# A change to a kernel

A Trainium2 kernel in raw Bass. Each change is traced through the code before it is run; then its result is given, and at the end why.

## The inputs

From the reference program:

~~~python
D_MODEL = 1024
BATCH = 1
SEQ = 1024
DEPTH = 2
N_MIXERS = 2
N_ATTN_LAYERS = (DEPTH + 1) // 2
N_MLSTM_LAYERS = DEPTH // 2
ATTN_HEADS = 16
ATTN_HEAD_DIM = D_MODEL // ATTN_HEADS
DILATION_PATTERNS = ((128, 1), (512, 4), (2048, 16))
N_GROUPS = len(DILATION_PATTERNS)
ATTN_GROUP_WIDTH = ATTN_HEADS * ATTN_HEAD_DIM
ATTN_IN_WIDTH = 3 * N_GROUPS * ATTN_GROUP_WIDTH
REL_BUCKETS = 32
REL_MAX_DISTANCE = 2048
MLSTM_HEADS = 4
MLSTM_V_DIM = D_MODEL // MLSTM_HEADS
MLSTM_QK_DIM = MLSTM_V_DIM // 2
MLSTM_CHUNK = 64
CONV_WIDTH = 4
MLSTM_QK_WIDTH = 2 * MLSTM_HEADS * MLSTM_QK_DIM
MLSTM_VW = MLSTM_HEADS * MLSTM_V_DIM
MLSTM_IN_WIDTH = MLSTM_QK_WIDTH + MLSTM_VW + D_MODEL + 2 * MLSTM_HEADS
D_FF = 4 * D_MODEL
EPS = 1e-6
kernel_name = "hybrid_dilated_attn_mlstm_trunk"
_drawn_inputs = setup_inputs
def setup_inputs(seed: int = 0) -> dict:
    key = jax.random.key(seed)
    ks = jax.random.split(key, 20)
    f32 = jnp.float32
    res_scale = (2.0 * DEPTH) ** -0.5
    nrm = lambda k, shape, sc: jax.random.normal(k, shape, f32) * sc
    f_bias = jnp.linspace(3.0, 6.0, MLSTM_HEADS, dtype=f32)
    gate_bias = jnp.concatenate([
        nrm(ks[9], (N_MLSTM_LAYERS, MLSTM_HEADS), 0.1),
        f_bias[None] + nrm(ks[10], (N_MLSTM_LAYERS, MLSTM_HEADS), 0.1)], axis=-1)
    return {
        "x": nrm(ks[0], (BATCH, SEQ, D_MODEL), 1.0),
        "mixer_norm": 1.0 + nrm(ks[1], (DEPTH, D_MODEL), 0.02),
        "mlp_norm": 1.0 + nrm(ks[2], (DEPTH, D_MODEL), 0.02),
        "rel_bias": nrm(ks[3], (REL_BUCKETS, N_GROUPS, ATTN_HEADS), 0.5),
        "attn_w_in": nrm(ks[4], (N_ATTN_LAYERS, D_MODEL, ATTN_IN_WIDTH), D_MODEL ** -0.5),
        "attn_q_gain": 1.0 + nrm(ks[5], (N_ATTN_LAYERS, N_GROUPS, ATTN_HEAD_DIM), 0.02),
        "attn_k_gain": 1.0 + nrm(ks[6], (N_ATTN_LAYERS, N_GROUPS, ATTN_HEAD_DIM), 0.02),
        "attn_w_out": nrm(ks[7], (N_ATTN_LAYERS, ATTN_GROUP_WIDTH, D_MODEL), ATTN_GROUP_WIDTH ** -0.5 * res_scale),
        "mlstm_w_in": nrm(ks[8], (N_MLSTM_LAYERS, D_MODEL, MLSTM_IN_WIDTH), D_MODEL ** -0.5),
        "mlstm_gate_bias": gate_bias,
        "mlstm_conv_w": nrm(ks[11], (N_MLSTM_LAYERS, CONV_WIDTH, MLSTM_QK_WIDTH), CONV_WIDTH ** -0.5),
        "mlstm_conv_b": nrm(ks[12], (N_MLSTM_LAYERS, MLSTM_QK_WIDTH), 0.02),
        "mlstm_out_gain": 1.0 + nrm(ks[13], (N_MLSTM_LAYERS, MLSTM_HEADS, MLSTM_V_DIM), 0.02),
        "mlstm_w_out": nrm(ks[14], (N_MLSTM_LAYERS, MLSTM_VW, D_MODEL), MLSTM_VW ** -0.5 * res_scale),
        "mlp_w_in": nrm(ks[15], (DEPTH, D_MODEL, D_FF), D_MODEL ** -0.5),
        "mlp_w_out": nrm(ks[16], (DEPTH, D_FF, D_MODEL), D_FF ** -0.5 * res_scale),
    }
def setup_inputs(seed=0):
    import zlib
    import numpy as np
    out = dict(_drawn_inputs(seed))
    spreads = {}
    factors = {'mixer_norm': 7.587,
     'mlp_norm': 3.364,
     'attn_q_gain': 8.0,
     'attn_k_gain': 8.0,
     'mlstm_conv_b': 200.0,
     'mlstm_out_gain': 186.36}
    for name, (base, spread) in spreads.items():
        noise = np.random.default_rng([zlib.crc32(name.encode()), seed]).standard_normal(out[name].shape)
        drawn = base * np.exp(spread * noise) if base else spread * noise
        out[name] = __import__('jax').numpy.asarray(drawn.astype(out[name].dtype))
    for name, factor in factors.items():
        out[name] = (out[name] * factor).astype(out[name].dtype)
    return out
~~~

## The kernel

This version passes the check below. Parts that the changes do not touch are left out, as marked.

~~~python
import math
from contextlib import ExitStack, contextmanager
import numpy as np
import concourse.bass as bass
from concourse import mybir
F32 = mybir.dt.float32
F32R = mybir.dt.float32r
ALU = mybir.AluOpType
ACT = mybir.ActivationFunctionType
AX = mybir.AxisListType
P = 128
DM = 1024
SEQ = 1024
KT = DM // P
TT = SEQ // P
HALF = 512
# ... lines 17 to 19 left out
HEADS = 16
HD = DM // HEADS
PAIRS = HEADS // 2
SECTIONS = PAIRS * NG
# ... lines 24 to 33 left out
def bias_onehot():
    out = np.zeros((NG, REL_BUCKETS + 1, BIAS_LEN), np.float32)
    exact = REL_BUCKETS // 2
    for g, (window, dilation) in enumerate(GROUPS):
        band = window // dilation
        for x in range(BIAS_LEN):
            step = x - (P - 1)
# ... lines 41 to 48 left out
def split_matmul(pe, out, a_hi, a_lo, b_hi, b_lo, first, last):
    pe.matmul(out, a_hi, b_hi, start=first, stop=False)
    pe.matmul(out, a_hi, b_lo, start=False, stop=False)
    return pe.matmul(out, a_lo, b_hi, start=False, stop=last)
def perm_view(ap, g, width):
    if g == 0:
        return ap
    return ap.rearrange("p (i r) -> p r i", r=GROUPS[g][1])
def perm_dest(buf, g, t0, width):
    if g == 0:
        return buf[:, t0:t0 + width]
    d = GROUPS[g][1]
    if g == 1:
        n, i0 = t0 // HALF, (t0 % HALF) // d
        return buf.rearrange("p (r n i) -> p r n i", r=d, n=2)[:, :, n, i0:i0 + width // d]
    return buf.rearrange("p (r i) -> p r i", r=d)[:, :, t0 // d:(t0 + width) // d]
# ... lines 65 to 77 left out
def phase_semaphores(nc, prefix, earlier=()):
    made = list(earlier)
    def sem(name):
        made.append(nc.alloc_semaphore(name=prefix + name))
        return made[-1]
    yield sem
# ... lines 84 to 92 stand in the diff
EARLY = KT // 2
PROJECTED = 2 * EARLY
class AttentionBuffers:
# ... lines 96 to 102 left out
    def below_x(self, nc, ctx):
        sb = lambda n, s, d=F32: ctx.enter_context(nc.sbuf_tensor(n, s, d, side="right"))
        self.w1 = sb("w1_hi", [P, KT, W3], F32R), sb("w1_lo", [P, KT, W3], F32R)
        self.raw = sb("raw", [P, 4, W3])
        self.sq = sb("sq", [P, 2 * P])
        self.v_out = sb("v_out", [P, 2, P])
# ... lines 109 to 116 left out
        self.stream = WeightStream(nc, ctx, self.sem_of(nc), "first", [w_out[n] for n in range(KT)])
# ... lines 118 to 140 left out
def attention_phase(nc, ones, ident, buffers, first, banks, total, norm_gain, hT_hi, hT_lo, x_dram, x_rows, rel_bias, onehot, wqkv,
                    q_gain, k_gain, bias_dram, yT_dram):
    with ExitStack() as ctx:
        sb = lambda n, s, d=F32: ctx.enter_context(nc.sbuf_tensor(n, s, d))
        sem = ctx.enter_context(phase_semaphores(nc, "at_"))
        raw, sq, v_out = buffers.raw, buffers.sq, buffers.v_out
        w_hi, w_lo = (buffers.w0[0], buffers.w1[0]), (buffers.w0[1], buffers.w1[1])
        qk_hi = sb("qk_hi", [P, 2, 2, SEQ], F32R)
        qk_lo = sb("qk_lo", [P, 2, 2, SEQ], F32R)
# ... lines 150 to 153 left out
        qkn = sb("qkn", [P, 2, 2 * P])
# ... lines 155 to 161 left out
        stat = sb("stat", [P, 2, 4 * TT])
        neg_max = sb("neg_max", [P, 2, 2 * TT])
        gains = sb("gains", [P, 2, NG])
# ... lines 165 to 168 left out
        minus_half = sb("minus_half", [P, TT])
        norm_g = sb("norm_g", [P, KT])
        mean = sb("mean", [P, TT])
        eps_mean = sb("eps_mean", [P, TT])
        r_col = sb("r_col", [P, TT])
# ... lines 174 to 176 left out
        x_tiles = [b[:, i, :] for b in (buffers.v_raw, o_g0, w_bc) for i in range(2)]
        x_tiles += [buffers.o_g2[:, 0, :], prob[:].rearrange("p a h k -> p (a h k)")]
        row_tiles = [total[:]] + [shared[i][:].rearrange("p g x -> p (g x)")[:, 0:SEQ] for i in range(2)] + x_tiles[0:5]
        x_sum = sb("x_sum", [P, TT])
# ... lines 181 to 183 left out
        grown = sb("grown", [64, NG, 2, 16])
        part = sb("part", [64, NG, 2, 16])
# ... lines 186 to 192 stand in the diff
        raw_in = [sem(f"raw_in{i}") for i in range(4)]
        gains_in = sem("gains_in")
        bias_in = [sem(f"bias_in{g}") for g in range(NG)]
        w_hi_done, w_lo_done = sem("w_hi_done"), sem("w_lo_done")
        qk_mm, turned = sem("qk_mm"), sem("turned")
        scored, p_turned, pv_done = sem("scored"), sem("p_turned"), sem("pv_done")
        squared, reduced, rs_done, qkn_done = sem("squared"), sem("reduced"), sem("rs_done"), sem("qkn_done")
        var_done = sem("var_done")
        turn_hi, turn_lo = sem("turn_hi"), sem("turn_lo")
        v_kept, v_stored, v_in = sem("v_kept"), [sem(f"v_stored{i}") for i in range(2)], [sem(f"v_in{i}") for i in range(2)]
# ... lines 203 to 210 left out
        set_done, half_set = sem("set_done"), sem("half_set")
        x_in, norm_in = [sem(f"x_in{k}") for k in range(KT)], sem("norm_in")
        h_hi_done, h_lo_done = sem("h_hi_done"), sem("h_lo_done")
        rows_in = [sem(f"rows_in{t}") for t in range(TT)]
        summed, mean_done, root_done = sem("summed"), sem("mean_done"), sem("root_done")
        rel_in, hot_in, filled, zeroed, unit_set = sem("rel_in"), sem("hot_in"), sem("filled"), sem("zeroed"), sem("unit_set")
# ... lines 217 to 247 left out
        def unit_scores(h, g, u):
            if g == 2:
                return ps_s[h][:, P * (u % 4):P * (u % 4 + 1)]
            c0 = 2 * P * (u % 2)
            return ps_s[h][:, c0 + (0 if has_prev(g, u) else P):c0 + 2 * P]
        @block.sync
        def _(sp):
            sp.dma_start(norm_g[:], norm_gain).then_inc(norm_in, 16)
            def rows_of(t):
                sp.dma_start(row_tiles[t], x_rows[t * P:(t + 1) * P, :]).then_inc(rows_in[t], 16)
            for n in range(TT):
                sp.dma_start(x_tiles[n], x_dram[n * P:(n + 1) * P, :]).then_inc(x_in[n], 16)
                if n < 4:
                    sp.dma_start(raw[:, n], wqkv[n]).then_inc(raw_in[n], 16)
# ... lines 262 to 271 stand in the diff
            sp.dma_start(gains[0:HD, 1, :], k_gain).then_inc(gains_in, 16)
            sp.dma_start(gains[HD:P, 1, :], k_gain).then_inc(gains_in, 16)
            for n in range(TT, TT + 4):
                sp.wait_ge(w_lo_done, n - 3)
                sp.dma_start(raw[:, n % 4], wqkv[n]).then_inc(raw_in[n % 4], 16)
            sp.dma_start(rel[0:REL_BUCKETS, :], rel_bias.rearrange("b g h -> b (g h)")).then_inc(rel_in, 16)
            sp.wait_ge(summed, TT)
            sp.dma_start(hot, onehot.rearrange("g b x -> b g x")).then_inc(hot_in, 16)
            def step(st, j):
                N = st
                T = TT * N + j
                if 1 <= T <= TT * SECTIONS:
# ... lines 284 to 287 left out
                    sp.wait_ge(v_kept, T)
                    sp.dma_start(v_dram[sec % 2, t * P:(t + 1) * P, :], v_out[:, t % 2, :]).then_inc(v_stored[t % 2], 16)
                    if t % 4 == 3:
                        if sec == 0:
                            sp.wait_ge(h_lo_done, KT)
                            sp.wait_ge(summed, TT)
                        if sec >= 2:
                            sp.wait_ge(v_lo_done, TT * (sec - 1))
                        for slot in range(2):
                            sp.wait_ge(v_stored[slot], 16 * (T // 2))
                        for dest, src in unit_order(sec, t // 4):
                            sp.dma_start(dest, src).then_inc(v_in[t // 4], 16)
# ... lines 300 to 309 stand in the diff
                    if st >= NG:
                        sp.wait_ge(neg_done, TT * N - 2 * TT)
# ... lines 312 to 365 left out
                if st == SECTIONS and j == 1:
# ... lines 367 to 372 left out
                    for k in range(KT):
                        sp.dma_start(first.xT[:, k, :], first.x_dram[k * P:(k + 1) * P, :]).then_inc(x_kept, 16)
                    sp.dma_start(first.gain[:, 0, :], first.mlp_gain).then_inc(gain_in, 16)
                    sp.dma_start(first.gain[:, 1, :], first.mixer_gain).then_inc(gain_in, 16)
                if st == LAST_SUPER and j == 1:
                    first.load(sp, 4)
                    first.load(sp, 5)
            run_supersteps(step)
# ... lines 381 to 383 left out
        def _(pe):
            def step(st, j):
                N = st
                T = TT * N + j
                U = T - TT
                par = st % 2
# ... lines 390 to 401 stand in the diff
                        mm = split_matmul(pe, ps_qk[j % 2][:, 0:W3],
                                          hT_hi[:, k, j * P:(j + 1) * P], hT_lo[:, k, j * P:(j + 1) * P],
                                          w_hi[par][:, k, :], w_lo[par][:, k, :], k == 0, k == KT - 1)
                    if ks[-1] == KT - 1:
                        mm.then_inc(qk_mm, 1)
                def turn_tiles():
                    rows = j == 1 and 2 <= st <= SECTIONS and (st - 2) % NG < 2
# ... lines 409 to 420 stand in the diff
                    if rows:
                        pe.wait_ge(exp_done, U - 1)
                        pe.wait_ge(neg_done, U - 1)
                        mm = pe.transpose(ps_t[0:4 * TT, 3 * P:4 * P], stat[:, (st - 2) % 2, :], ident[:])
                    mm.then_inc(turned, 1)
                def weigh_values():
                    if has_unit(st, j, 2):
# ... lines 428 to 436 left out
                        first = 0 if has_prev(g, u) else 1
                        for b in range(first, 2):
                            slot = (whole - 1 + b) % 3
                            mm = split_matmul(pe, ps_o[:, 0:2 * P], v_hi[:, slot, :], v_lo[:, slot, :],
                                              pT_hi[:, b, :], pT_lo[:, b, :], b == first, b == 1)
                        mm.then_inc(pv_done, 1)
                def turn_probabilities():
                    if has_unit(st, j, 1):
# ... lines 445 to 450 left out
                        for h in range(2):
                            for b in range(0 if has_prev(g, u) else 1, 2):
                                c = (2 * b + h) * P
                                mm = pe.transpose(ps_p[:, c:c + P], prob[:, u % 2, h, b * P:(b + 1) * P], ident[:])
                        mm.then_inc(p_turned, 1)
                def scores():
                    if has_unit(st, j, 0) and j % units_at_once((st - 1) % NG) == 0:
# ... lines 458 to 464 left out
                        for u in range(head, head + units_at_once(g)):
                            k0 = (u - 1) * P if has_prev(g, u) else u * P
                            for h in range(2):
                                rows = slice(HD * h, HD * h + HD)
                                mm = split_matmul(pe, unit_scores(h, g, u),
# ... lines 470 to 473 left out
                def project(outputs, ks):
                    for k in ks:
                        pe.wait_ge(y_lo_done, k + 1)
                        for i in outputs:
                            if k == 0:
                                first.stream.ready(pe, i // 2)
                                if i == 0:
                                    pe.wait_ge(qkn_done, TT * SECTIONS)
                                    pe.wait_ge(v_kept, TT * SECTIONS)
                                if i == 3:
                                    pe.wait_ge(rows_done, 2 * PAIRS)
                                    pe.wait_ge(turn_lo, TT * SECTIONS)
# ... lines 486 to 493 left out
                            wk_hi, wk_lo = first.stream.block(i // 2, k)
                            mm = split_matmul(pe, banks[i][:], wk_hi, wk_lo, y_hi[:, k, c0:c0 + HALF], y_lo[:, k, c0:c0 + HALF],
# ... lines 496 to 510 stand in the diff
                    scores()
                else:
                    scores()
                    turn_probabilities()
                if TT * SECTIONS + 3 <= T < TT * SECTIONS + 3 + KT - 1:
                    project((0, 1, 2), [T - TT * SECTIONS - 3])
                if st == SECTIONS + 1 and j == 2:
# ... lines 518 to 523 stand in the diff
                pe.wait_ge(filled, 1)
# ... lines 525 to 550 stand in the diff
                U = T - TT
                par = st % 2
                def exponentials():
                    if has_unit(st, j, 1):
# ... lines 555 to 560 left out
                        for h in range(2):
                            a = act.activation(prob[:, u % 2, h, c0:2 * P], unit_scores(h, g, u), ACT.Exp,
                                               bias=neg_max[:, sp_, h * TT + u:h * TT + u + 1],
                                               accum_out=stat[:, sp_, (2 + h) * TT + u:(2 + h) * TT + u + 1])
                        a.then_inc(exp_done, 1)
                def turned_tiles():
                    if 1 <= T <= TT * SECTIONS:
                        act.wait_ge(turned, T)
                        sec, t = divmod(T - 1, TT)
                        g = sec % NG
                        for a in range(2):
                            ins = act.activation(perm_dest(qk_hi[:, sec % 2, a, :], g, t * P, P),
                                                 perm_view(ps_t[:, a * P:(a + 1) * P], g, P), ACT.Copy,
                                                 scale=gains[:, a, g:g + 1])
                        ins.then_inc(turn_hi, 1)
                def outputs():
                    if has_unit(st, j, 2):
# ... lines 578 to 587 left out
                        act.copy(ob[0:HD, u * P:(u + 1) * P], ps_o[0:HD, 0:P])
                        act.copy(ob[HD:P, u * P:(u + 1) * P], ps_o[HD:P, P:2 * P]).then_inc(o_done, 1)
                def unit_values():
                    if has_unit(st, j, 1):
                        sec, u = unit(st, j, 1)
                        for half in halves_needed(sec, u):
                            act.wait_ge(v_in[half], v_loads(sec))
# ... lines 595 to 614 stand in the diff
                    if has_unit(st, j, 1):
                        sec, u = unit(st, j, 1)
                        b0 = 0 if has_prev(sec % NG, u) else 1
# ... lines 618 to 628 stand in the diff
                if j == 3 and st >= 4 and (st - 4) % NG == 0:
                    act.wait_ge(diff_done, (st - 4) // NG + 1)
                    act.activation(grown[:], diff[:], ACT.Exp).then_inc(grown_done, 1)
                if j == 0:
                    turned_tiles()
                    squares_and_values()
                else:
                    squares_and_values()
                    turned_tiles()
                outputs()
                turned_probabilities()
                if st == SECTIONS - 1 and j in (4, 6):
                    first.high(act, j // 2 - 2)
# ... lines 642 to 644 left out
                if st == SECTIONS + 1 and j == 3:
                    act.wait_ge(piece_used, 1)
                    first.high(act, 2)
                if st == LAST_SUPER and j == 0:
                    act.wait_ge(piece_used, 2)
                    first.high(act, 3)
# ... lines 651 to 657 stand in the diff
            dve.memset(rel[REL_BUCKETS:REL_BUCKETS + 1, :], MASKED).then_inc(filled, 1)
            dve.wait_ge(norm_in, 16)
            for k in range(KT):
# ... lines 661 to 673 stand in the diff
                dve.wait_ge(mean_done, 1)
                dve.tensor_scalar(eps_mean[:], mean[:], EPS, None, ALU.mult).then_inc(mean_done, 1)
                dve.wait_ge(mean_done, 2)
            def bias_rows():
                dve.wait_ge(bias_mm, NG)
                for g in range(NG):
                    dve.tensor_copy(vec[:, g, :], ps_bias[g][0:HEADS, 0:BIAS_LEN]).then_inc(bias_copied, 1)
            def step(st, j):
# ... lines 682 to 684 left out
                def maxima():
                    if has_unit(st, j, 1):
# ... lines 687 to 692 left out
                        many = units_at_once(g)
# ... lines 694 to 706 left out
                def turned_tiles():
                    if j == 1 and 2 <= st <= SECTIONS and (st - 2) % NG < 2:
                        if T <= TT * SECTIONS:
                            dve.wait_ge(turn_hi, T)
                        else:
                            dve.wait_ge(turned, T)
                        if st >= 3:
                            dve.wait_ge(rows_out, 16 * (2 * ((st - 2) // NG) + (st - 2) % NG))
                        dve.tensor_copy(stat_rows[:], ps_t[0:4 * TT, 3 * P:4 * P]).then_inc(rows_done, 1)
                    if 1 <= T <= TT * SECTIONS:
                        dve.wait_ge(turn_hi, T)
                        sec, t = divmod(T - 1, TT)
                        g = sec % NG
                        for a in range(2):
                            ins = dve.scalar_tensor_tensor(
                                perm_dest(qk_lo[:, sec % 2, a, :], g, t * P, P),
                                perm_view(ps_t[:, a * P:(a + 1) * P], g, P), gains[:, a, g:g + 1],
                                perm_dest(qk_hi[:, sec % 2, a, :].bitcast(F32), g, t * P, P), ALU.mult, ALU.subtract)
                        ins.then_inc(turn_lo, 1)
# ... lines 726 to 740 stand in the diff
                    if has_unit(st, j, 1):
                        sec, u = unit(st, j, 1)
                        b0 = 0 if has_prev(sec % NG, u) else 1
                        dve.wait_ge(p_hi_done, U)
                        dve.tensor_tensor(pT_lo[:, b0:2, :], ps_p[:].rearrange("p (b c) -> p b c", b=2)[:, b0:2, :],
                                          pT_hi[:, b0:2, :].bitcast(F32), ALU.subtract).then_inc(p_lo_done, 1)
                def normalise():
# ... lines 748 to 766 stand in the diff
                    k = T - TT * SECTIONS - 2
                    dve.wait_ge(y_hi_done, k + 1)
                    dve.tensor_tensor(y_lo[:, k, :], y_lo[:, k, :].bitcast(F32), y_hi[:, k, :].bitcast(F32), ALU.subtract)\
                        .then_inc(y_lo_done, 1)
                if st == LAST_SUPER and j == 5:
                    dve.wait_ge(y_hi_done, KT)
                    dve.tensor_tensor(y_lo[:, KT - 1, :], o_raw[0][:, (PAIRS - 1) % 2, :], y_hi[:, KT - 1, :].bitcast(F32),
                                      ALU.subtract).then_inc(y_lo_done, 1)
                if j == 0:
                    turned_tiles()
                    variances()
                else:
                    variances()
                    turned_tiles()
                normalise()
                turned_probabilities()
            def merge_step(st, j):
                if st >= 4 and (st - 4) % NG == 0:
# ... lines 785 to 795 left out
                    if j == 2:
# ... lines 797 to 803 left out
                        for g in range(NG):
                            ins = dve.tensor_tensor(nat(diff[:, g], g), m[g], nat(top[:], g), ALU.subtract)
                        ins.then_inc(diff_done, 1)
                    if j == 4:
# ... lines 808 to 817 left out
                        for g in range(NG):
                            ins = dve.tensor_tensor(share[:, g], grown[:, g], den[:], ALU.mult)
                        ins.then_inc(share_done, 1)
                    if j == 7:
# ... lines 822 to 824 left out
                        dve.tensor_tensor(o0, o0, w_bc[:, 0, :], ALU.mult).then_inc(y_step, 1)
                if st >= 5 and (st - 5) % NG == 0:
                    pair = (st - 5) // NG
                    o0 = o_raw[0][:, ((st - 5) // NG) % 2, :]
                    if j == 1:
                        dve.wait_ge(wbc_in[1], 32 * pair + 32)
                        w = split_tokens(w_bc[:, 1, :], 1)
                        dve.tensor_tensor(w, w, natural_view(o_raw[1][:, 0, :], 1), ALU.mult).then_inc(y_step, 1)
                    if j == 2:
                        dve.wait_ge(y_step, 5 * pair + 2)
                        dve.tensor_tensor(o0, o0, w_bc[:, 1, :], ALU.add).then_inc(y_step, 1)
                    if j == 3:
                        dve.wait_ge(wbc_in[0], 64 * pair + 64)
                        w = split_tokens(w_bc[:, 0, :], 2)
                        dve.tensor_tensor(w, w, natural_view(o_raw[2][:, 0, :], 2), ALU.mult).then_inc(y_step, 1)
# ... lines 840 to 847 stand in the diff
                pool.tensor_tensor(w_lo[par][:, k, :], raw[:, slot, :], w_hi[par][:, k, :].bitcast(F32),
                                   ALU.subtract).then_inc(w_lo_done, 1)
            pool.memset(ones[:], 1.0).then_inc(unit_set, 1)
            pool.memset(ident[:], 0.0).then_inc(zeroed, 1)
            pool.wait_ge(zeroed, 1)
            pool.affine_select(out=ident[:], in_=ident[:], compare_op=ALU.not_equal, fill=1.0,
                               base=0, pattern=[[-1, P]], channel_multiplier=1).then_inc(unit_set, 1)
            pool.memset(minus_half[:], -0.5).then_inc(half_set, 1)
            for k in range(KT):
# ... lines 857 to 862 stand in the diff
                U = T - TT
                if st + 1 < SECTIONS:
                    pool.wait_ge(w_hi_done, T + TT + 1)
                    lo_part(j % 4, (st + 1) % 2, j)
                if has_unit(st, j, 1):
                    sec, u = unit(st, j, 1)
                    slot = (U - 1) % 3
                    pool.wait_ge(v_hi_done, U)
# ... lines 871 to 882 stand in the diff
                if st == SECTIONS + 1 and j == 3:
# ... lines 884 to 890 stand in the diff
        self.pieces, self.done_at, self.begun = pieces, None, 0
        self.raw = ctx.enter_context(nc.sbuf_tensor(f"{name}_raw", [P, self.RAW, DM], F32, side=side))
        self.hi = ctx.enter_context(nc.sbuf_tensor(f"{name}_w_hi", [P, 2, DM], F32R, side=side))
        self.lo = ctx.enter_context(nc.sbuf_tensor(f"{name}_w_lo", [P, 2, DM], F32R, side=side))
        self.raw_in = [sem(f"raw_in{i}") for i in range(self.RAW)]
        self.hi_done, self.lo_done = sem("w_hi_done"), sem("w_lo_done")
    def load(self, sp, n):
        if n >= self.RAW:
            sp.wait_ge(self.lo_done, n - self.RAW + 1)
        sp.dma_start(self.raw[:, n % self.RAW, :], self.pieces[n]).then_inc(self.raw_in[n % self.RAW], 16)
    def high(self, act, n):
        if n >= len(self.pieces):
            return
        act.wait_ge(self.raw_in[n % self.RAW], 16 * (n // self.RAW + 1))
# ... lines 905 to 940 left out
        self.ones, self.ident = sb("ones", [P, P], F32R), sb("ident", [P, P], F32R)
# ... lines 942 to 969 left out
class SecondProjection:
    SKIPPED = (0, 2)
    def __init__(self, nc, w_out, mlp_gain):
        self.mlp_gain = mlp_gain
        self.sems = []
        with ExitStack() as below:
            right = lambda n, s, d=F32: below.enter_context(nc.sbuf_tensor(f"second_{n}", s, d, side="right"))
# ... lines 977 to 1003 left out
        self.ident, self.plan, self.qk, self.v1, self.og_dram, self.second = ident, plan, qk, v1, og_dram, second
# ... lines 1005 to 1024 left out
        self.ps_in, self.ps_s, self.ps_k, self.ps_w = [banks[0], banks[3]], banks[1], banks[2], banks[4]
# ... lines 1026 to 1033 left out
        self.table, self.summed, self.root = sem("mc_table"), sem("mc_summed"), sem("mc_root")
# ... lines 1035 to 1328 left out
            sb("squared", [P, HALF]), sb("squares", [P, 2, HALF]))
# ... lines 1330 to 1395 left out
        hid_hi, hid_lo, positive, squared, squares = hid
# ... lines 1397 to 1403 left out
        x_squared, x_summed, h_hi_done, h_lo_done = sem("x_squared"), sem("x_summed"), sem("h_hi_done"), sem("h_lo_done")
        root_done, rstd_done = sem("root_done"), sem("rstd_done")
# ... lines 1406 to 1496 left out
            def roots(stage):
                for half in range(2):
                    act.wait_ge(freed, read(("mean", stage, half)))
                    act.activation(rstd[:, half_cols(half)], rstd[:, half_cols(half)], ACT.Sqrt).then_inc(root_done, 1)
                if stage == 1:
                    act.wait_ge(freed, read(("mean", 1, 2)))
                    act.activation(mix.rcol[:], mix.rcol[:], ACT.Sqrt).then_inc(root_done, 1)
# ... lines 1504 to 1580 left out
                    dve.tensor_scalar(rstd[:, half_cols(half)], bank(("mean", stage, half))[:], 1.0 / DM, EPS, ALU.mult, ALU.add)\
                        .then_inc(freed, 1)
                else:
                    dve.tensor_scalar(mix.rcol[:], bank(("mean", stage, half))[:, 0:TT], 1.0 / DM, EPS, ALU.mult, ALU.add)\
# ... lines 1585 to 1766 left out
            def means(stage):
                pe.wait_ge(x_summed, 2 * KT * (stage + 1))
                for half in range(2):
                    key = ("mean", stage, half)
                    wait_bank(pe, key)
                    pe.matmul(bank(key)[:], ones[:], total[:, half_cols(half)], start=True, stop=True).then_inc(product, 1)
                if stage == 1:
                    key = ("mean", 1, 2)
                    wait_bank(pe, key)
                    for t in range(TT):
                        mm = pe.matmul(bank(key)[:, t:t + 1], total[:, t * P:(t + 1) * P], ones[:, 0:1], start=True, stop=True)
                    mm.then_inc(product, 1)
# ... lines 1779 to 1895 left out
def split_hidden(nc, name):
    with nc.sbuf_tensor(f"{name}_hT_hi", [P, KT, SEQ], F32R) as hi, nc.sbuf_tensor(f"{name}_hT_lo", [P, KT, SEQ], F32R) as lo:
        yield hi, lo
def trunk(nc, xT_in, x_rows, mixer_gain, mlp_gain, rel_bias, onehot, wqkv, q_gain, k_gain, attn_wo, qk_pieces, vo_pieces,
# ... lines 1900 to 1903 left out
    with ExitStack() as ctx:
        ones = ctx.enter_context(nc.sbuf_tensor("ones", [P, P], F32))
        ident = ctx.enter_context(nc.sbuf_tensor("ident", [P, P], F32))
        ctx.enter_context(nc.sbuf_tensor("line_pad", [P, LINE_PAD], F32, side="right"))
        total = ctx.enter_context(nc.sbuf_tensor("total", [P, SEQ], F32, side="right"))
# ... lines 1909 to 1911 left out
        xT = ctx.enter_context(nc.sbuf_tensor("xT", [P, KT, SEQ], F32, side="right"))
        with ExitStack() as cell:
# ... lines 1914 to 1919 left out
            qk = cell.enter_context(nc.sbuf_tensor("mlstm_qk", [P, QK_PIECES, SEQ], F32))
# ... lines 1921 to 1980 left out
~~~

## The check

Each version is built for the chip and then run in the instruction-level simulator with its race detector on. The run must end, and the outputs must be finite and agree with the reference within bounds. A version can fail by a data race, a semaphore race, a deadlock, NaN or inf, wrong values, a read of memory that it has not written, or a refusal by the build. The simulator fills memory that was never written with NaN and refuses most reads of bytes that still belong to an earlier tile.

## Change 1, to the kernel above

~~~diff
--- before.py
+++ after.py
@@ -84,9 +84,9 @@
     nc.clear_and_free_semaphores(made)
     nc.all_engine_barrier()
 LAST_SUPER = SECTIONS + 2
-ROWS_ON_VECTOR = (2, 3, 4)
-def run_supersteps(step):
-    for st in range(LAST_SUPER + 1):
+WIDE = 4
+def run_supersteps(step, first=0):
+    for st in range(first, LAST_SUPER + 1):
         for j in range(TT):
             step(st, j)
 W3 = 3 * P
@@ -186,7 +186,10 @@
         den = sb("den", [64, 2, 16])
         share = sb("share", [64, NG, 2, 16])
         ps_qk, ps_t, ps_s, ps_p, ps_o = banks[0:2], banks[3], banks[4:6], banks[6], banks[7]
-        ps_bias = [ps_p, ps_o, ps_s[0]]
+        opening_banks = [banks[2], banks[5], banks[6], banks[7], banks[4], banks[1], banks[0], banks[2]]
+        ps_bias = [ps_p, ps_o, ps_s[1]]
+        opening_ss, opening_var, opening_rs = [b.rearrange("p (t h) -> p t h", h=4)
+                                               for b in (stat[:, 0], stat[:, 1], neg_max[:].rearrange("p a b -> p (a b)"))]
         stat_dram = nc.dram_tensor("stat_dram", [NG, 2, 2, SEQ], F32, kind="Internal").ap()
         v_dram = nc.dram_tensor("v_dram", [2, SEQ, P], F32, kind="Internal").ap()
         share_dram = nc.dram_tensor("share_dram", [NG, 2, SEQ], F32, kind="Internal").ap()
@@ -262,10 +265,9 @@
             for n in range(4, TT):
                 sp.wait_ge(w_lo_done, n - 3)
                 sp.dma_start(raw[:, n % 4], wqkv[n]).then_inc(raw_in[n % 4], 16)
-                if n < 7:
-                    rows_of(n - 4)
-            for t in range(3, TT):
-                sp.wait_ge(h_lo_done, t - 2)
+            for t in range(TT):
+                if t >= 3:
+                    sp.wait_ge(h_lo_done, t - 2)
                 rows_of(t)
             sp.dma_start(gains[0:HD, 0, :], q_gain).then_inc(gains_in, 16)
             sp.dma_start(gains[HD:P, 0, :], q_gain).then_inc(gains_in, 16)
@@ -300,10 +302,10 @@
                 if TT * st + j + 12 < TT * SECTIONS:
                     sp.wait_ge(w_lo_done, T + 9)
                     sp.dma_start(raw[:, j % 4], wqkv[T + 12]).then_inc(raw_in[j % 4], 16)
-                if st == 0 and j == 4:
+                if st == 0 and j == 7:
                     sp.wait_ge(bias_copied, NG)
                     sp.dma_start(bias_dram.rearrange("g h x -> h g x"), vec).then_inc(bias_out, 16)
-                if j == (2 if st else 6) and st < SECTIONS:
+                if j == (2 if st else 7) and st < SECTIONS:
                     g, pair = st % NG, st // NG
                     if st == 0:
                         sp.wait_ge(bias_out, 16)
@@ -390,12 +392,10 @@
                 def products(ks):
                     if st >= SECTIONS:
                         return
-                    if T >= 2 and ks[0] == 0:
+                    if ks[0] == 0:
                         pe.wait_ge(qkn_done, T - 1)
                         pe.wait_ge(v_kept, T - 1)
                     for k in ks:
-                        if T == 0:
-                            pe.wait_ge(h_lo_done, k + 1)
                         if j == 0:
                             pe.wait_ge(w_hi_done, TT * N + k + 1)
                             pe.wait_ge(w_lo_done, TT * N + k + 1)
@@ -409,12 +409,9 @@
                     tile = 1 <= T <= TT * SECTIONS
                     if not (rows or tile):
                         return
-                    if T >= 2:
-                        pe.wait_ge(turn_hi, T - 1)
-                        pe.wait_ge(turn_lo, T - 1)
+                    pe.wait_ge(turn_hi, T - 1)
+                    pe.wait_ge(turn_lo, T - 1)
                     if tile:
-                        if T == 1:
-                            pe.wait_ge(unit_set, 2)
                         pe.wait_ge(qkn_done, T)
                         for a in range(2):
                             mm = pe.transpose(ps_t[:, a * P:(a + 1) * P], qkn[:, (j - 1) % 2, a * P:(a + 1) * P], ident[:])
@@ -496,15 +493,13 @@
                                               k == 0, False)
                             if k == KT - 2 and i % 2 == 1:
                                 mm.then_inc(piece_used, 1)
-                if j == 0 and st >= 1:
+                if j == 0:
                     products(range(KT // 2))
                     turn_tiles()
                     products(range(KT // 2, KT))
                 else:
                     products(range(KT))
                     turn_tiles()
-                if T == 2:
-                    bias_rows()
                 weigh_values()
                 if j == 0:
                     turn_probabilities()
@@ -518,6 +513,49 @@
                     project((3,), range(KT - 1))
                     project((4, 5), range(KT - 1))
                     project((6, 7), range(KT - 1))
+            def tile_products(t, k):
+                return split_matmul(pe, opening_banks[t][:, 0:W3],
+                                    hT_hi[:, k, t * P:(t + 1) * P], hT_lo[:, k, t * P:(t + 1) * P],
+                                    w_hi[0][:, k, :], w_lo[0][:, k, :], k == 0, k == KT - 1)
+            def one_tile(t, ks):
+                for k in ks:
+                    mm = tile_products(t, k)
+                if ks[-1] == KT - 1:
+                    mm.then_inc(qk_mm, 1)
+            def turn_tile(t):
+                if t >= 1:
+                    pe.wait_ge(turn_hi, t)
+                    pe.wait_ge(turn_lo, t)
+                pe.wait_ge(qkn_done, t + 1)
+                for a in range(2):
+                    mm = pe.transpose(ps_t[:, a * P:(a + 1) * P], qkn[:, t % 2, a * P:(a + 1) * P], ident[:])
+                mm.then_inc(turned, 1)
+            def opening():
+                for k in range(KT):
+                    pe.wait_ge(w_hi_done, k + 1)
+                    pe.wait_ge(w_lo_done, k + 1)
+                    pe.wait_ge(h_lo_done, k + 1)
+                    for t in range(WIDE):
+                        mm = tile_products(t, k)
+                        if k == KT - 1:
+                            mm.then_inc(qk_mm, 1)
+                one_tile(4, range(KT))
+                one_tile(5, range(KT))
+                pe.wait_ge(unit_set, 2)
+                turn_tile(0)
+                one_tile(6, range(KT // 2))
+                turn_tile(1)
+                one_tile(6, range(KT // 2, KT))
+                turn_tile(2)
+                pe.wait_ge(v_kept, 1)
+                one_tile(7, range(KT // 2))
+                turn_tile(3)
+                one_tile(7, range(KT // 2, KT))
+                turn_tile(4)
+                pe.wait_ge(v_kept, 4)
+                bias_rows()
+                turn_tile(5)
+                turn_tile(6)
             def bias_rows():
                 pe.wait_ge(rel_in, 16)
                 pe.wait_ge(hot_in, 16)
@@ -525,26 +563,78 @@
                 for g in range(NG):
                     pe.matmul(ps_bias[g][0:HEADS, 0:BIAS_LEN], rel[:, g * HEADS:(g + 1) * HEADS], hot[:, g, :],
                               start=True, stop=True).then_inc(bias_mm, 1)
-            run_supersteps(step)
+            opening()
+            run_supersteps(step, 1)
         @block.scalar
         def _(act):
             def hi_part(n, slot, par, k):
                 act.copy(w_hi[par][:, k, :], raw[:, slot, :]).then_inc(w_hi_done, 1)
             def row_sum(t):
-                if t not in ROWS_ON_VECTOR:
-                    act.wait_ge(rows_in[t], 16)
-                    act.activation(row_tiles[t], row_tiles[t], ACT.Square, accum_out=x_sum[:, t:t + 1]).then_inc(summed, 1)
-            act.wait_ge(norm_in, 16)
-            for k in range(KT):
-                act.wait_ge(x_in[k], 16)
-                act.activation(hT_hi[:, k, :], x_tiles[k], ACT.Copy, scale=norm_g[:, k:k + 1]).then_inc(h_hi_done, 1)
-                act.wait_ge(raw_in[k % 4], 16 * (k // 4 + 1))
-                hi_part(k, k % 4, 0, k)
-                if k == KT - 2:
-                    row_sum(0)
-            for t in range(1, TT):
-                row_sum(t)
-            act.wait_ge(set_done, 2)
+                act.wait_ge(rows_in[t], 16)
+                act.activation(row_tiles[t], row_tiles[t], ACT.Square, accum_out=x_sum[:, t:t + 1]).then_inc(summed, 1)
+            def squares(t):
+                act.wait_ge(qk_mm, t + 1)
+                if t >= 1:
+                    act.wait_ge(reduced, t)
+                act.activation(sq[:], opening_banks[t][:, 0:2 * P], ACT.Square).then_inc(squared, 1)
+            def values(t):
+                if t >= 2:
+                    act.wait_ge(v_stored[t % 2], 16 * (t // 2))
+                act.activation(v_out[:, t % 2, :], opening_banks[t][:, 2 * P:W3], ACT.Copy, scale=r_col[:, t:t + 1])\
+                    .then_inc(v_kept, 1)
+            def turned_tile(t):
+                act.wait_ge(turned, t + 1)
+                for a in range(2):
+                    ins = act.activation(perm_dest(qk_hi[:, 0, a, :], 0, t * P, P), perm_view(ps_t[:, a * P:(a + 1) * P], 0, P),
+                                         ACT.Copy, scale=gains[:, a, 0:1])
+                ins.then_inc(turn_hi, 1)
+            def next_weights(k):
+                act.wait_ge(raw_in[k % 4], 16 * (3 + k // 4))
+                hi_part(TT + k, k % 4, 1, k)
+            def opening():
+                act.wait_ge(norm_in, 16)
+                for k in range(KT):
+                    act.wait_ge(x_in[k], 16)
+                    act.activation(hT_hi[:, k, :], x_tiles[k], ACT.Copy, scale=norm_g[:, k:k + 1]).then_inc(h_hi_done, 1)
+                    act.wait_ge(raw_in[k % 4], 16 * (k // 4 + 1))
+                    hi_part(k, k % 4, 0, k)
+                row_sum(0)
+                row_sum(2)
+                squares(0)
+                row_sum(4)
+                for t in range(1, WIDE):
+                    squares(t)
+                row_sum(6)
+                next_weights(0)
+                next_weights(1)
+                squares(4)
+                act.wait_ge(set_done, 2)
+                act.wait_ge(root_done, 1)
+                values(0)
+                values(1)
+                turned_tile(0)
+                squares(5)
+                turned_tile(1)
+                values(2)
+                values(3)
+                next_weights(2)
+                turned_tile(2)
+                squares(6)
+                values(4)
+                next_weights(3)
+                turned_tile(3)
+                values(5)
+                next_weights(4)
+                squares(7)
+                turned_tile(4)
+                values(6)
+                next_weights(5)
+                turned_tile(5)
+                values(7)
+                next_weights(6)
+                turned_tile(6)
+                next_weights(7)
+            opening()
             def step(st, j):
                 N = st
                 T = TT * N + j
@@ -595,20 +685,16 @@
                         act.copy(v_hi[:, (U - 1) % 3, :], v_raw[:, sec % 2, u, :]).then_inc(v_hi_done, 1)
                 def weights():
                     if st + 1 < SECTIONS:
-                        if j == 0 and st >= 1:
+                        if j == 0:
                             act.wait_ge(qk_mm, TT * N)
                         act.wait_ge(raw_in[j % 4], 32 * N + 16 * (3 + j // 4))
                         hi_part(T, j % 4, (st + 1) % 2, j)
                 def squares_and_values():
                     if st < SECTIONS:
                         act.wait_ge(qk_mm, T + 1)
-                        if T >= 1:
-                            act.wait_ge(reduced, T)
+                        act.wait_ge(reduced, T)
                         act.activation(sq[:], ps_qk[j % 2][:, 0:2 * P], ACT.Square).then_inc(squared, 1)
-                        if T >= 2:
-                            act.wait_ge(v_stored[j % 2], 16 * (T // 2))
-                        if T == 0:
-                            act.wait_ge(root_done, 1)
+                        act.wait_ge(v_stored[j % 2], 16 * (T // 2))
                         act.activation(v_out[:, j % 2, :], ps_qk[j % 2][:, 2 * P:W3], ACT.Copy, scale=r_col[:, j:j + 1])\
                             .then_inc(v_kept, 1)
                 def turned_probabilities():
@@ -618,11 +704,6 @@
                         act.wait_ge(p_turned, U)
                         act.copy(pT_hi[:, b0:2, :],
                                  ps_p[:].rearrange("p (b c) -> p b c", b=2)[:, b0:2, :]).then_inc(p_hi_done, 1)
-                if st == 0:
-                    weights()
-                    squares_and_values()
-                    turned_tiles()
-                    return
                 weights()
                 exponentials()
                 unit_values()
@@ -651,7 +732,7 @@
                 if st == LAST_SUPER and j == 5:
                     act.wait_ge(y_step, 5 * PAIRS)
                     act.copy(y_hi[:, KT - 1, :], o_raw[0][:, (PAIRS - 1) % 2, :]).then_inc(y_hi_done, 1)
-            run_supersteps(step)
+            run_supersteps(step, 1)
         @block.vector
         def _(dve):
             dve.memset(bias[2][64:P, :, 64:P], MASKED).then_inc(set_done, 1)
@@ -661,13 +742,71 @@
                 dve.wait_ge(h_hi_done, k + 1)
                 dve.scalar_tensor_tensor(hT_lo[:, k, :], x_tiles[k], norm_g[:, k:k + 1], hT_hi[:, k, :].bitcast(F32),
                                          ALU.mult, ALU.subtract).then_inc(h_lo_done, 1)
-                if k >= KT - len(ROWS_ON_VECTOR):
-                    t = ROWS_ON_VECTOR[k - KT + len(ROWS_ON_VECTOR)]
-                    dve.wait_ge(rows_in[t], 16)
-                    dve.tensor_tensor_reduce(row_tiles[t], row_tiles[t], row_tiles[t], 1.0, 0.0, ALU.mult, ALU.add,
-                                             x_sum[:, t:t + 1]).then_inc(summed, 1)
-            dve.wait_ge(gains_in, 64)
-            dve.tensor_scalar(gains[:, 0, :], gains[:, 0, :], HD ** -0.5, None, ALU.mult).then_inc(set_done, 1)
+            def row_sum(t):
+                dve.wait_ge(rows_in[t], 16)
+                dve.tensor_tensor_reduce(row_tiles[t], row_tiles[t], row_tiles[t], 1.0, 0.0, ALU.mult, ALU.add,
+                                         x_sum[:, t:t + 1]).then_inc(summed, 1)
+            def sums(t):
+                dve.wait_ge(squared, t + 1)
+                dve.tensor_reduce(opening_ss[:, t, :], sq[:].rearrange("p (h e) -> p h e", e=HD), AX.X, ALU.add)\
+                    .then_inc(reduced, 1)
+            def variance(t, many):
+                dve.wait_ge(reduced, t + many)
+                means = eps_mean[:, t:t + many].rearrange("p (t o) -> p t o", o=1).to_broadcast([P, many, 4])
+                dve.scalar_tensor_tensor(opening_var[:, t:t + many, :], opening_ss[:, t:t + many, :], 1.0 / HD, means,
+                                         ALU.mult, ALU.add).then_inc(var_done, many)
+            def normed(t):
+                dve.wait_ge(rs_done, t + 1)
+                if t >= 2:
+                    dve.wait_ge(turned, t - 1)
+                dve.tensor_tensor(qkn[:, t % 2, :].rearrange("p (h e) -> p h e", e=HD),
+                                  opening_banks[t][:, 0:2 * P].rearrange("p (h e) -> p h e", e=HD),
+                                  opening_rs[:, t, :].rearrange("p (h o) -> p h o", o=1).to_broadcast([P, 4, HD]), ALU.mult)\
+                    .then_inc(qkn_done, 1)
+            def turned_low(t):
+                dve.wait_ge(turn_hi, t + 1)
+                for a in range(2):
+                    ins = dve.scalar_tensor_tensor(
+                        perm_dest(qk_lo[:, 0, a, :], 0, t * P, P), perm_view(ps_t[:, a * P:(a + 1) * P], 0, P),
+                        gains[:, a, 0:1], perm_dest(qk_hi[:, 0, a, :].bitcast(F32), 0, t * P, P), ALU.mult, ALU.subtract)
+                ins.then_inc(turn_lo, 1)
+            def opening():
+                row_sum(1)
+                row_sum(3)
+                sums(0)
+                row_sum(5)
+                for t in range(1, WIDE):
+                    sums(t)
+                row_sum(7)
+                means()
+                variance(0, WIDE)
+                dve.wait_ge(gains_in, 64)
+                dve.tensor_scalar(gains[:, 0, :], gains[:, 0, :], HD ** -0.5, None, ALU.mult).then_inc(set_done, 1)
+                sums(4)
+                variance(4, 1)
+                normed(0)
+                normed(1)
+                dve.wait_ge(set_done, 2)
+                turned_low(0)
+                normed(2)
+                sums(5)
+                variance(5, 1)
+                turned_low(1)
+                normed(3)
+                turned_low(2)
+                normed(4)
+                sums(6)
+                variance(6, 1)
+                turned_low(3)
+                normed(5)
+                sums(7)
+                variance(7, 1)
+                turned_low(4)
+                normed(6)
+                turned_low(5)
+                normed(7)
+                bias_rows()
+                turned_low(6)
             def means():
                 dve.wait_ge(summed, TT)
                 dve.tensor_scalar(mean[:], x_sum[:], 1.0 / DM, EPS, ALU.mult, ALU.add).then_inc(mean_done, 1)
@@ -726,15 +865,11 @@
                 def variances():
                     if st < SECTIONS:
                         dve.wait_ge(squared, T + 1)
-                        if T >= 1:
-                            dve.wait_ge(var_done, T)
+                        dve.wait_ge(var_done, T)
                         dve.tensor_reduce(ss[:], sq[:].rearrange("p (h e) -> p h e", e=HD), AX.X, ALU.add)\
                             .then_inc(reduced, 1)
                         dve.wait_ge(reduced, T + 1)
-                        if T >= 1:
-                            dve.wait_ge(rs_done, T)
-                        if T == 0:
-                            means()
+                        dve.wait_ge(rs_done, T)
                         dve.scalar_tensor_tensor(var[:], ss[:], 1.0 / HD, eps_mean[:, j:j + 1].to_broadcast([P, 4]),
                                                  ALU.mult, ALU.add).then_inc(var_done, 1)
                 def turned_probabilities():
@@ -748,19 +883,11 @@
                     if st < SECTIONS:
                         dve.wait_ge(rs_done, T + 1)
                         dve.wait_ge(v_kept, T + 1)
-                        if T >= 2:
-                            dve.wait_ge(turned, T - 1)
+                        dve.wait_ge(turned, T - 1)
                         dve.tensor_tensor(qkn[:, j % 2, :].rearrange("p (h e) -> p h e", e=HD),
                                           ps_qk[j % 2][:, 0:2 * P].rearrange("p (h e) -> p h e", e=HD),
                                           rs[:].rearrange("p (h o) -> p h o", o=1).to_broadcast([P, 4, HD]), ALU.mult)\
                             .then_inc(qkn_done, 1)
-                if st == 0:
-                    variances()
-                    turned_tiles()
-                    normalise()
-                    if j == 3:
-                        bias_rows()
-                    return
                 maxima()
                 merge_step(st, j)
                 if TT * SECTIONS + 2 <= T < TT * SECTIONS + 2 + KT - 1:
@@ -840,8 +967,8 @@
                     if j == 4:
                         dve.wait_ge(y_step, 5 * pair + 4)
                         dve.tensor_tensor(o0, o0, w_bc[:, 0, :], ALU.add).then_inc(y_step, 1)
-            dve.wait_ge(set_done, 2)
-            run_supersteps(step)
+            opening()
+            run_supersteps(step, 1)
         @block.gpsimd
         def _(pool):
             def lo_part(slot, par, k):
@@ -857,6 +984,31 @@
                 pool.wait_ge(w_hi_done, k + 1)
                 lo_part(k % 4, 0, k)
             pool.wait_ge(half_set, 1)
+            def next_low(k):
+                pool.wait_ge(w_hi_done, TT + k + 1)
+                lo_part(k % 4, 1, k)
+            def roots(t, many):
+                pool.wait_ge(var_done, t + many)
+                pool.tensor_tensor(opening_rs[:, t:t + many, :],
+                                   opening_var[:, t:t + many, :],
+                                   minus_half[:, 0:4].rearrange("p (o h) -> p o h", o=1).to_broadcast([P, many, 4]), ALU.pow)\
+                    .then_inc(rs_done, many)
+            def opening():
+                roots(0, WIDE)
+                pool.tensor_tensor(r_col[:], mean[:], minus_half[:], ALU.pow).then_inc(root_done, 1)
+                roots(4, 1)
+                next_low(0)
+                next_low(1)
+                roots(5, 1)
+                next_low(2)
+                roots(6, 1)
+                next_low(3)
+                next_low(4)
+                roots(7, 1)
+                next_low(5)
+                next_low(6)
+                next_low(7)
+            opening()
             def step(st, j):
                 N = st
                 T = TT * N + j
@@ -871,12 +1023,8 @@
                     pool.tensor_tensor(v_lo[:, slot, :], v_raw[:, sec % 2, u, :], v_hi[:, slot, :].bitcast(F32),
                                        ALU.subtract).then_inc(v_lo_done, 1)
                 if st < SECTIONS:
-                    if T == 0:
-                        pool.wait_ge(mean_done, 1)
-                        pool.tensor_tensor(r_col[:], mean[:], minus_half[:], ALU.pow).then_inc(root_done, 1)
                     pool.wait_ge(var_done, T + 1)
-                    if TT * st + j >= 1:
-                        pool.wait_ge(qkn_done, T)
+                    pool.wait_ge(qkn_done, T)
                     pool.tensor_tensor(rs[:], var[:], minus_half[:, 0:4], ALU.pow).then_inc(rs_done, 1)
                 if st == SECTIONS - 1 and j in (4, 6):
                     first.low(pool, j // 2 - 2)
@@ -884,7 +1032,7 @@
                     first.low(pool, 2)
                 if st == LAST_SUPER and j == 0:
                     first.low(pool, 3)
-            run_supersteps(step)
+            run_supersteps(step, 1)
 class WeightStream:
     RAW = 2
     def __init__(self, nc, ctx, sem, name, pieces, side="left"):
~~~

### Trace

1. The hunks, in order.
 - `run_supersteps` gains `first`; `ROWS_ON_VECTOR` becomes `WIDE = 4`.
 - `opening_banks` names banks 2, 5, 6, 7, 4, 1, 0, 2 for tiles 0 to 7. `ps_bias[2]` moves from bank 4 to bank 5. `opening_ss/var/rs` are views of `stat[:,0]`, `stat[:,1]` and `neg_max`.
 - Sync: the row loads move behind the raw loads; the bias store and load move to j = 7.
 - Tensor: superstep 0 becomes `opening()`, and the guards for T < 2 are dropped.
 - Scalar: row sums 0, 2, 4, 6, with `squares`, `values`, `turned_tile` and `next_weights`.
 - Vector: row sums 1, 3, 5, 7, with `sums`, `variance`, `normed` and `turned_low`.
 - Pool: `roots` and `next_low`. All but sync then run from superstep 1.

2. Shapes of the views. `stat` is [P,2,32], so `stat[:,0]` becomes [P,8,4]. `neg_max` is [P,2,16], 32 columns, also [P,8,4]. `variance(0,4)` writes [P,4,4] from equal shapes with `eps_mean` broadcast over 4. All of these are SBUF, so Pool may read them. Each product has 384 fp32 columns, 1536 bytes, within one bank.

3. Do the increments by `many` keep the counts? `var_done` goes 4, 5, 6, 7, 8 and `rs_done` does the same. `roots(4,1)` waits for 5, and `normed(0)` waits for `rs_done` 1, which arrives as 4. Superstep 1 at T = 8 waits for `var_done` 8 and `rs_done` 8. The counts fit. The Trainium skill speaks of compute increments of 1; whether 4 is refused is not shown, so some risk stays.

4. Are the inputs of the statistics ready? `means()` waits for `summed` 8, from four scalar and four vector row sums. It then waits for `mean_done` 2 before `eps_mean` is read. Pool's `r_col` reads `mean` without a direct wait, but `roots(0,4)` has already met `var_done` 4, which Vector raises after `means()`. The reads are ordered.

5. Can `sq`, with one slot, be overwritten early? `squares(t)` waits for `reduced` t, and `sums(t)` for `squared` t+1. At T = 8 the scalar step waits for `reduced` 8. It closes.

6. Row tiles: `rows_of(3)` overwrites x_tiles[0] and waits for `h_lo_done` 1; `rows_of(7)` overwrites x_tiles[4] after 5. `h_lo_done` follows `h_hi_done`, so both readers are finished. Tiles 0 to 2 do not use x_tiles.

7. Is there a cycle between sync and scalar?
 - Sync at T = 0 waits for `w_lo_done` 9, hence `next_low(0)`, hence `roots(4,1)`, hence `squares(4)`. Scalar reaches that after `next_weights(0)` and `(1)`, whose raw pieces 8 and 9 are loaded before superstep 0.
 - `values(2)` needs `v_stored[0]` 16, issued at T = 1. `values(3)` needs the store at T = 2, behind `w_lo_done` 10, which is met.
 - T = 2 ends at 11: `next_weights(2)` follows `values(3)` on scalar, and that store is issued before the wait.
 - `values(5)` needs the store of t = 3 at T = 4, behind `w_lo_done` 12; `next_weights(3)` is earlier. `next_weights(4)` needs raw_in[0] 64, from piece 12 loaded at T = 0.
 - `values(7)` needs the store of t = 5 at T = 6, behind 14: `next_low(5)` follows `roots(7,1)`, hence `squares(7)`, and both it and `next_weights(5)` precede `values(7)`.
 No cycle there.

8. Tensor against Vector: `turn_tile(5)` needs `turn_lo` 5, from `turned_low(4)`, which stands behind `sums(7)`. `sums(7)` needs tile 7, whose last product follows `turn_tile(3)`, needing `qkn_done` 4 and `turn_lo` 3. Those come earlier. `normed(7)` needs `turned` 6, issued after the bias products, whose `hot_in` comes before sync's superstep 0. `turn_tile(6)` needs `turn_lo` 6, and `turned_low(5)` stands before `normed(7)`. Progress is possible throughout.

9. Bank reuse by the tensor engine.
 - Tile 7 overwrites bank 2: `turn_tile(0)` met `qkn_done` 1, so `normed(0)` has read, and `v_kept` 1 covers `values(0)`.
 - The bias products overwrite banks 6, 7 and 5 (tiles 2, 3, 1): `qkn_done` 5 and `v_kept` 4 cover them.
 - T = 8 writes bank 0 (tile 6): it waits for `qkn_done` 7 and `v_kept` 7.
 - T = 9 writes bank 1 and waits for 8.
 - Bank 5 is scored into only after the bias copy: `turn_tiles` at T = 8 waits for `turn_lo` 7, which Vector raises behind its bias copies; the score's own waits are partly left out.

10. `qkn` has two slots: `normed(t)` waits for `turned` t-1, the turn of tile t-2. `ps_t`: `turn_tile(t)` waits for `turn_hi` and `turn_lo` t, and `turned_low` waits for `turn_hi`. So Scalar and Vector take turns on bank 3.

11. Do Scalar and Vector also take turns on the projection banks? The steady code has, in `normalise`, `dve.wait_ge(v_kept, T + 1)` before it reads `ps_qk[j % 2]`. It does not protect `qkn` or `rs`; it sets the vector read behind the scalar read of the value columns in the same bank. `normed` waits only for
`dve.wait_ge(rs_done, t + 1)` and, for t >= 2, `dve.wait_ge(turned, t - 1)`.
No `v_kept` wait stands in it or in vector's `opening()`.

12. Can another chain order the two for tile 0? Vector: `sums(4)`, `variance(4, 1)`, `normed(0)`, with `rs_done` already 4 possible. Scalar: `squares(4)`, `set_done` 2, `root_done` 1, `values(0)`. `set_done` 2 comes from instructions before `normed(0)`, and `root_done` from Pool, which has waited on Vector only for `var_done` 4; neither says anything of `normed(0)`. Vector's last news from Scalar is `squared` 5, raised by `squares(4)`, before `values(0)`. So `values(0)` reads bank 2 columns 256:384 while `normed(0)` reads bank 2 columns 0:256, both in all four quadrants. Neither waits for the other, and both become ready just after `squares(4)`.

13. Other tiles. `normed(1)` and `values(1)` share bank 5 likewise. For tile 2, `values(2)` follows `turned_tile(1)` on Scalar; `normed(2)` needs only `turned` 1 and `rs_done` 3. For tile 4, `normed(4)` needs `turned` 3 and `rs_done` 5, with `values(4)` behind `squares(6)`. They are unordered too.

14. Does read against read count? The Trainium skill, on PSUM, says that a ScalarE read and a VectorE read of one bank and quadrant at once raise the collision error even at disjoint columns, and that colliding readers mostly get wrong data. The printed steady code keeps such pairs apart by waits.

15. Weighing: no deadlock, stale slot or unwritten read appears, and the values come out right if the reads are benign. The fault met first is the unordered pair of `values(t)` and `normed(t)` on one PSUM bank, from tile 0 on. Doubt remains whether the detector reports two reads, and less over the increment of 4. The forecast is a PSUM bank conflict.

Verdict before the run: it fails with a data race (chance of passing: 32 in 100).

### Result

The version failed with a data race.

~~~text
PsumBankConflict: PSUM bank conflict (core 0): Activation READ(ps_free) and the earlier DVE READ(ps_free) both use PSUM bank 2, partitions 0-31, and nothing orders them: the earlier instruction is DVE instruction #29 and engine Activation is only synchronized with DVE instructions through #26.
Prior Instruction I-16261 : DVE TensorTensor wait:S[at_rs_done]>=1 out=[dt.float32@qkn_set:[[512, 128], [1, 256]]] in=[dt.float32@ps_free_set:[[512, 128], [1, 256]], dt.float32@neg_max_set:[[32, 128], [1, 4], [0, 64]]] op=AluOpType.mult  update:S[at_qkn_done]++1
Current Instruction I-12273 : ACT Activation wait:S[at_root_done]>=1 out=[dt.float32@v_out_set:[[256, 128], [1, 128]]] in=[dt.float32@ps_free_set+256:[[512, 128], [1, 128]], 0, dt.float32@r_col_set:[[8, 128], [1, 1]], 0] func=ActivationFunctionType.Copy  update:S[at_v_kept]++1
~~~

## Trying a fix

Steps 11 and 12 found it: `normed(0)`, waiting on `at_rs_done` 1, and `values(0)`, waiting on `at_root_done` 1, both read bank 2. Activation knows DVE only through #26; the read is #29. The helper serves tiles 0 to 7, so its `v_kept` wait mends all.

~~~diff
--- before.py
+++ after.py
@@ -758,4 +758,5 @@
             def normed(t):
                 dve.wait_ge(rs_done, t + 1)
+                dve.wait_ge(v_kept, t + 1)
                 if t >= 2:
                     dve.wait_ge(turned, t - 1)
~~~

Each `normed(t)` now follows `values(t)`, the last scalar read of its bank. The risk is a new cycle. `values(2)` needs `turned_low(0)` and `sums(4)`, `values(4)` needs `sums(5)`, and `values(7)` needs `turned_low(4)` and `variance(7, 1)`; all stand earlier on Vector. The stores need only `w_lo_done` counts whose roots are already fed. No cycle was found. A second fault in left-out lines or in the reuse of `stat` and `neg_max` remains possible. Chance of passing: 86 in 100.

The patched version passed the check.

The pass confirms that the wait orders the pairs and closes no cycle; the patched version was not run on a chip. It cures the fault and gives up the overlap of each pair's reads. A `qkn_done` wait in `values` is an untested other place. Two forecast phrases are too strong: tile 7 reuses `banks[2]`, so `values(0)` is not its last scalar read, and stores also need `sp.wait_ge(v_kept, T)`.

## Why change 1 failed

The deciding rule is in the Trainium skill's PSUM page: two engines may not be in one bank and quadrant at once, reads included. It measured the collision error and mostly wrong reads for this pairing, so a chip whose reads overlap would be harmed (not run). Before the change, `dve.wait_ge(v_kept, T + 1)` in `normalise` kept such reads apart; `normed` was written without its counterpart.

The trace in hindsight. Steps 11 and 12 decided it, and both hold.

The result settles step 15's doubt: the detector reports two reads of one bank. It also eases step 3's doubt, since the patched version keeps the `many` increments of 4 and passes the simulator. Step 13's further pairs are not named in the message, but the same wait in `normed` covers every tile.

To carry over. When a loop is rewritten as a hand-ordered opening, list each wait of the old body and find its counterpart; a wait that guards no data may be what keeps two engines' reads of one PSUM bank apart.
